# A change to a kernel

A Trainium2 kernel in raw Bass. Each change is traced through the code before it is run; then its result is given, and at the end why.

## The inputs

From the reference program:

~~~python
D_MODEL = 1024
BATCH = 1
SEQ = 512
DEPTH = 1
DEC_BATCH = 8
DEC_SEQ = 4
PAST_LEN = 1024
PAGE_SIZE = 128
HEAD_DIM = 64
N_Q_HEADS = 8
N_KV_HEADS = 2
Q_PER_KV = N_Q_HEADS // N_KV_HEADS
WINDOW = 128
ATTN_BLOCK = 128
ATTN_WIDTH = N_Q_HEADS * HEAD_DIM
KV_WIDTH = N_KV_HEADS * HEAD_DIM
CONV_WIDTH = D_MODEL // 4
CONV_K = 3
N_MEM = 256
N_MEM_HEADS = 4
MEM_WIDTH = N_MEM_HEADS * HEAD_DIM
MIX_WIDTH = ATTN_WIDTH + CONV_WIDTH + MEM_WIDTH
IN_WIDTH = ATTN_WIDTH + 2 * KV_WIDTH + 3 * CONV_WIDTH + MEM_WIDTH
N_EXPERTS = 32
TOP_K = 4
D_FF = D_MODEL
SWIGLU_LIMIT = 7.0
SWIGLU_ALPHA = 1.702
MOE_BLOCK = 128
EPS = 1e-5
ATTN_SCALE = HEAD_DIM ** -0.5
kernel_name = "hybrid_swa_shortconv_memxattn_moe_step"
_drawn_inputs = setup_inputs
def setup_inputs(seed: int = 0) -> dict:
    key = jax.random.key(seed)
    ks = jax.random.split(key, 24)
    f32 = jnp.float32
    win_len = min(WINDOW, PAST_LEN)
    def nrm(k, shape, scale):
        return jax.random.normal(k, shape, f32) * scale
    return {
        'x_prompt': nrm(ks[0], (BATCH, SEQ, D_MODEL), 1.0),
        'x_sample': nrm(ks[1], (DEC_BATCH, DEC_SEQ, D_MODEL), 1.0),
        'mem_prompt': nrm(ks[2], (BATCH, N_MEM, D_MODEL), 1.0),
        'cache_win_k': nrm(ks[3], (DEPTH, DEC_BATCH, win_len, N_KV_HEADS, HEAD_DIM), 1.0),
        'cache_win_v': nrm(ks[4], (DEPTH, DEC_BATCH, win_len, N_KV_HEADS, HEAD_DIM), 1.0),
        'state_conv': nrm(ks[5], (DEPTH, DEC_BATCH, CONV_K - 1, CONV_WIDTH), 1.0),
        'cache_mem_k': nrm(ks[6], (DEPTH, DEC_BATCH, N_MEM, N_MEM_HEADS, HEAD_DIM), 1.0),
        'cache_mem_v': nrm(ks[7], (DEPTH, DEC_BATCH, N_MEM, N_MEM_HEADS, HEAD_DIM), 1.0),
        'g_attn_norm': 1.0 + nrm(ks[8], (DEPTH, D_MODEL), 0.01),
        'w_in': nrm(ks[9], (DEPTH, D_MODEL, IN_WIDTH), D_MODEL ** -0.5),
        'conv_w': nrm(ks[10], (DEPTH, CONV_K, CONV_WIDTH), CONV_K ** -0.5),
        'attn_sinks': nrm(ks[11], (DEPTH, N_Q_HEADS), 0.5),
        'g_mem_norm': 1.0 + nrm(ks[12], (DEPTH, D_MODEL), 0.01),
        'w_mem_kv': nrm(ks[13], (DEPTH, D_MODEL, 2 * MEM_WIDTH), D_MODEL ** -0.5),
        'g_mix_out': 1.0 + nrm(ks[14], (DEPTH, MIX_WIDTH), 0.01),
        'w_out': nrm(ks[15], (DEPTH, MIX_WIDTH, D_MODEL), MIX_WIDTH ** -0.5),
        'g_ffn_norm': 1.0 + nrm(ks[16], (DEPTH, D_MODEL), 0.01),
        'w_router': nrm(ks[17], (DEPTH, D_MODEL, N_EXPERTS), D_MODEL ** -0.5),
        'b_router': nrm(ks[18], (DEPTH, N_EXPERTS), 0.01),
        'w_gate_up': nrm(ks[19], (DEPTH, N_EXPERTS, D_MODEL, 2 * D_FF), D_MODEL ** -0.5),
        'b_gate_up': nrm(ks[20], (DEPTH, N_EXPERTS, 2 * D_FF), 0.01),
        'w_down': nrm(ks[21], (DEPTH, N_EXPERTS, D_FF, D_MODEL), D_FF ** -0.5),
        'b_down': nrm(ks[22], (DEPTH, N_EXPERTS, D_MODEL), 0.01),
        'g_final': 1.0 + nrm(ks[23], (D_MODEL,), 0.01),
    }
def setup_inputs(seed=0):
    import zlib
    import numpy as np
    out = dict(_drawn_inputs(seed))
    spreads = {}
    factors = {'g_mem_norm': 2.885, 'b_gate_up': 8.0, 'b_down': 8.0, 'g_final': 5.795}
    for name, (base, spread) in spreads.items():
        noise = np.random.default_rng([zlib.crc32(name.encode()), seed]).standard_normal(out[name].shape)
        drawn = base * np.exp(spread * noise) if base else spread * noise
        out[name] = __import__('jax').numpy.asarray(drawn.astype(out[name].dtype))
    for name, factor in factors.items():
        out[name] = (out[name] * factor).astype(out[name].dtype)
    return out
~~~

## The kernel

This version passes the check below. Parts that the changes do not touch are left out, as marked.

~~~python
from contextlib import ExitStack
import numpy as np
import concourse.bass as bass
from concourse import mybir
F32 = mybir.dt.float32
F32R = mybir.dt.float32r
I32 = mybir.dt.int32
U32 = mybir.dt.uint32
ALU = mybir.AluOpType
ACT = mybir.ActivationFunctionType
AX = mybir.AxisListType
P = 128
# ... lines 13 to 21 left out
NE, TOPK = 32, 4
# ... lines 23 to 25 left out
ROWS = [P, P, P, P, NSM]
# ... lines 27 to 29 left out
EXTRA = 20
FROM_TABLE = 10
TOP_KEY = 32768
UB = 4
NCH = 6
CHW = 4096
HALVES = 2 * NCH
# ... lines 37 to 39 left out
assert NE % UB == 0 and EXTRA % UB == 0 and HALVES % HBUF == 0
BLOCKS = -(-NT // CAP)
assert EXTRA >= (NT * TOPK) // CAP
_C = {}
_n = 0
for _name, _w in (("ident", P), ("tri", P), ("ones", P), ("dist", 256), ("slot", CAP),
                  ("tokid", NTT), ("sel", 8), ("valid", NTT), ("iota", NE), ("blk", EXTRA),
# ... lines 47 to 50 left out
def constants():
# ... lines 52 to 77 left out
    put("blk", np.arange(EXTRA)[None, :])
# ... lines 79 to 82 left out
def build(nc, x_prompt, x_sample, mem_prompt, cache_win_k, cache_win_v, win_kT, mem_kT, cache_mem_v,
# ... lines 84 to 87 left out
    with ctx:
# ... lines 89 to 98 left out
        def sem(name):
            if name not in sems:
                sems[name] = ctx.enter_context(nc.semaphore(name))
            return sems[name]
# ... lines 103 to 128 left out
        eid_i = sb("eid_i", EXTRA + 1, I32)
# ... lines 130 to 196 left out
        NVC = NE + EXTRA + 2
# ... lines 198 to 207 left out
        nbig = max(NTT * TOPK, EXTRA) * NE
# ... lines 209 to 259 left out
        def counted(n):
            return n if isinstance(n, int) and n < FROM_TABLE else n - (NE - FROM_TABLE)
        def wait(eng, name, value):
            if not isinstance(value, int) or value > 0:
# ... lines 264 to 279 left out
        HALF_UNITS = [1 if kind in ("sswa", "smem") else 2 for kind, n, nh, w in UNITS]
# ... lines 281 to 324 left out
        def half_at(i, last):
            if i < HALVES:
                return (SEQ_LAST if last else SEQ)[i]
            return SEQ[i - HALVES][0] + 1, SEQ[i - HALVES][1]
        def place(n, i):
            return n * HALVES + (2 + i)
# ... lines 331 to 333 left out
        def _(sp):
# ... lines 335 to 407 left out
                    sp.wait_ge(sem("st_out"), 16 * N_OUT_STORES)
                    for q in range(3):
                        load_chunk(0, q)
                sp.wait_ge(sem("h_part"), 6 * (j + 1) if j < 4 else 26)
                if j + 2 < 4:
                    load_x(j + 2)
                sp.dma_start(y_tbl[j * P:j * P + ROWS[j], :], hrow[0:ROWS[j], j % 2, :]).then_inc(sem(f"st_h{j % 2}"), 16)
                sp.wait_ge(sem("hn_ready"), j + 1 if j < NTT - 1 else NTT + 1)
                sp.dma_start(hn_tbl[j * P:j * P + ROWS[j], :], hnr[0:ROWS[j], j % 2, :]).then_inc(sem(f"st_hn{j % 2}"), 16)
            sp.wait_ge(sem("lg_pe"), NTT)
            sp.wait_ge(sem("sq_pe"), NTT)
# ... lines 419 to 425 stand in the diff
            sp.wait_ge(sem("route_ready"), 1)
            flag = sp.value_load(flag_i[0:1, 0:1], min_val=0, max_val=1)
            def biases_in(m, expert, part):
                sp.wait_ge(sem("spare_bias_in"), m * 6 + (2 * part - 3))
                load_biases(expert, part)
            def refill(q, expert, used):
                sp.wait_ge(sem("w_used"), used)
                load_chunk(expert, q)
            def refills(n):
                for q in (1, 2):
                    refill(q, n + 1, n * HALVES + (2 * q + 2))
                biases_in(n + 1, n + 1, 2)
                for q in (3, 4):
                    refill(q, n + 1, n * HALVES + (2 * q + 2))
                biases_in(n + 2, n + 2, 0)
                refill(0, n + 2, n * HALVES + HALVES)
                biases_in(n + 2, n + 2, 1)
                refill(5, n + 1, n * HALVES + HALVES + 2)
# ... lines 444 to 446 left out
            for n in range(2 * UB):
                refills(n)
                if n == 2 * UB - 1:
                    sp.wait_ge(sem("table"), 16 * NTT * TOPK)
                    sp.dma_start(slot_sb[0:CAP], slot_tbl.rearrange("(s e) c -> s e c", e=NE)).then_inc(sem("ld_cst"), 16)
            with sp.Fori(2, NE // UB - 1) as it:
                for u in range(UB):
                    refills(it * UB + u)
# ... lines 455 to 457 left out
            for q in (1, 2):
                refill(q, n + 1, n * HALVES + (2 * q + 2))
            biases_in(n + 1, n + 1, 2)
            for q in (3, 4):
                refill(q, n + 1, n * HALVES + (2 * q + 2))
            refill(5, n + 1, n * HALVES + HALVES + 2)
# ... lines 464 to 473 left out
            sp.wait_ge(sem("w_used"), (NE - 1) * HALVES + 4)
# ... lines 475 to 478 left out
            with sp.If(flag > 0):
# ... lines 480 to 484 left out
                refill(0, e, n * HALVES + HALVES)
                refill(1, e, (NE - 1) * HALVES + 4)
                refill(2, e, (NE - 1) * HALVES + 6)
                with sp.Fori(0, EXTRA // UB) as it:
                    for u in range(UB):
                        n = it * UB + (NE + u)
                        e = sp.value_load(eid_i[0:1, bass.ds(it * UB + u, 1)], min_val=0, max_val=NE - 1)
                        refill(3, e, n * HALVES - 4)
                        refill(4, e, n * HALVES - 2)
                        f = sp.value_load(eid_i[0:1, bass.ds(it * UB + (u + 1), 1)], min_val=0, max_val=NE - 1)
                        refill(0, f, n * HALVES + 2)
                        biases_in(n + 1, f, 0)
                        refill(5, e, n * HALVES + 2)
                        refill(1, f, n * HALVES + 4)
                        refill(2, f, n * HALVES + 6)
                        biases_in(n + 1, f, 2)
                        biases_in(n + 1, f, 1)
                sp.wait_ge(sem("w_used"), (NE + EXTRA) * HALVES + 2)
                sp.wait_ge(sem("w_low"), (NE + EXTRA) * HALVES + 4)
                for q in range(2):
                    sp.wait_ge(sem(f"chunk{q}"), 16 * (NE + EXTRA + 1))
                sp.dma_start(gfin, g_final.rearrange("(a n) -> a n", a=1).broadcast_to([P, D])).then_inc(sem("ld_gf"), 16)
                sp.wait_ge(sem("scattered"), (NE + EXTRA - 1) * 16)
# ... lines 508 to 511 left out
        def _(pool):
# ... lines 513 to 537 left out
            def bias_rows(n, part):
                pool.wait_ge(sem(("ld_vec_bias0", "ld_mem0_bias1", "ld_mem1_bias2")[part]), n * 16 + 32)
                if not isinstance(n, int):
# ... lines 541 to 552 left out
            for j in range(1, NTT):
# ... lines 554 to 564 left out
                elif j == 2:
# ... lines 566 to 571 left out
            def slots(n, k):
                wait(pool, "info_pe", counted(n) - 1)
                nc.gpsimd.tensor_copy(rv[:, k % 2], rv_all[:, bass.ds(n, 1)].rearrange("p o j c -> p (o j) c")).then_inc(sem("rv_ready"), 1)
                pool.wait_ge(sem("rv_ready"), n)
            for par, n in ((0, 3), (1, 2)):
                pool.wait_ge(sem(f"st_hn{par}"), 16 * n)
            bound = pool.alloc_register("bound")
            pool.wait_ge(sem("eid_zero"), 1)
            none = pool.value_load(eid_i[0:1, EXTRA:EXTRA + 1], min_val=0, max_val=0)
            def table_rows(first, last):
                pool.wait_ge(sem("ld_gffn"), 32)
                pool.wait_ge(sem("slot_rows"), 1)
                pool.reg_add(bound, none, CAP * NE - 1)
                for i in range(first, last):
                    n = ROWS[i // TOPK]
                    nc.gpsimd.indirect_dma_start(
                        slot_tbl[:, :], bass.IndirectOffsetOnAxis(ap=slot_i[0:n, i:i + 1].bitcast(U32), axis=0),
                        slot_row[0:n, i, :], None, bounds_check=bound, oob_is_err=False).then_inc(sem("table"), 16)
            def table_slots(n, k):
                pool.wait_ge(sem("ld_cst"), 32)
                nc.gpsimd.tensor_copy(idx_i[0:CAP, k % UB:k % UB + 1], slot_sb[0:CAP, bass.ds(n, 1), 0])
                nc.gpsimd.tensor_copy(gcol[0:CAP, k % UB:k % UB + 1], slot_sb[0:CAP, bass.ds(n, 1), 1]).then_inc(sem("rv_ready"), 1)
                pool.wait_ge(sem("rv_ready"), n)
            def gather(n, k, table=False):
                if not table:
                    pool.wait_ge(sem("idx_ready"), counted(n) + 1)
                pool.reg_add(bound, none, NT - 1)
# ... lines 599 to 605 stand in the diff
                pool.reg_add(bound, none, NT - 1)
                nc.gpsimd.indirect_dma_start(
                    y_tbl[:, :], bass.IndirectOffsetOnAxis(ap=idx_i[0:CAP, (k - 1) % UB:(k - 1) % UB + 1].bitcast(U32), axis=0),
                    yrow[0:CAP, (k - 1) % 2, :], None,
                    bounds_check=bound, oob_is_err=False, compute_op=ALU.add).then_inc(sem("scattered"), 16)
            def head(m):
                if m:
                    slots(m, 0)
                    gather(m, 0)
                    for part in range(3):
                        bias_rows(m, part)
                slots(m + 1, 1)
# ... lines 618 to 635 stand in the diff
                    gather(n + 2, k + 2, table)
                if not last:
                    bias_rows(n + 1, 2)
# ... lines 639 to 645 stand in the diff
            pool.wait_ge(sem("route_ready"), 1)
            flag = pool.value_load(flag_i[0:1, 0:1], min_val=0, max_val=1)
            for par, n in ((0, 3), (1, 2)):
                pool.wait_ge(sem(f"st_h{par}"), 16 * n)
            for u in range(2 * UB):
                period(u, u)
            with pool.Fori(2, NE // UB - 1) as it:
                for u in range(UB):
                    period(it * UB + u, u, table=True)
            last_slots = bass.IndirectOffsetOnAxis(ap=idx_i[0:CAP, UB - 1:UB].bitcast(U32), axis=0)
            def rows_last(blocks, times):
                pool.wait_ge(sem("ld_gf"), 16 * times)
                pool.wait_ge(sem("scattered"), (blocks - 1) * 16)
                pool.reg_add(bound, none, NT - 1)
                nc.gpsimd.indirect_dma_start(yl[0:CAP, :], None, y_tbl[:, :], last_slots,
                                             bounds_check=bound, oob_is_err=False).then_inc(sem("ld_yl"), 16)
# ... lines 662 to 665 left out
            def last_store(times):
                pool.reg_add(bound, none, NT - 1)
# ... lines 668 to 671 left out
                nc.gpsimd.indirect_dma_start(y_out[:, :], last_slots, yl[0:CAP, :], None,
                                             bounds_check=bound, oob_is_err=False).then_inc(sem("st_last"), 16)
            for u in range(UB):
                period(NE - UB + u, u, u == UB - 1, u < 2, u == 2)
# ... lines 676 to 678 left out
            with pool.Else():
                head(NE)
                with pool.Fori(0, EXTRA // UB) as it:
                    for u in range(UB):
                        period(it * UB + (NE + u), u, overflow=True)
                rows_last(NE + EXTRA, 2)
                last_store(2)
        @block.scalar
        def _(ac):
# ... lines 688 to 736 left out
            def softmax_exp(i, part=0):
                kind, n, nh, w = UNITS[i]
                s, par, m = s_view(i), 8 * (i % 2), nh // HALF_UNITS[i]
                if part == 0:
# ... lines 741 to 743 left out
                    if kind in ("swa", "sswa"):
                        nc.scalar.activation(esum[:, par:par + nh], sarg[:, par:par + nh], ACT.Exp)
                for h in range(part * m, part * m + m):
                    src = s_psum(i)[:, h, :] if kind in ("mem", "smem") else s[:, h, :]
                    last = nc.scalar.activation(s[:, h, :], src, ACT.Exp, bias=negm[:, par + h:par + h + 1], scale=SCALE,
                                                accum_out=rsum[:, par + h:par + h + 1])
# ... lines 750 to 753 left out
            def probs_out(i, ks):
                kind, n, nh, w = UNITS[i]
                for k in ks:
# ... lines 757 to 760 left out
                    elif kind in ("mem", "smem"):
# ... lines 762 to 770 left out
            def attn_out(i):
# ... lines 772 to 775 left out
                elif kind == "mem":
                    nc.scalar.copy(zT[:, 6:8, n * P:(n + 1) * P], split(bank[:, 0:256], 2)).then_inc(sem("job_out"), 1)
                elif kind == "sswa":
# ... lines 779 to 904 left out
            def high_part(n, i, last=False):
                d, t = half_at(i, last)
                ac.wait_ge(sem(f"chunk{t // 2}"), n * 16 + 16 * (d + 1))
                wait(ac, "w_used", place(n, i) - (HBUF - 1))
                nc.scalar.copy(high_w(i), raw_w(t)).then_inc(sem("w_high"), 1)
            def y_rows(n, k, used):
                ac.wait_ge(sem("w_used"), used)
# ... lines 912 to 916 left out
            def gate_over(n, fh):
                ac.wait_ge(sem("w_used"), n * HALVES + 4 * fh + 4)
# ... lines 919 to 930 left out
            def bias_seed(n, q):
                ac.wait_ge(sem("bias_cast"), n * 6 + (q + 1))
                if q < 4 and (not isinstance(n, int) or n > 0):
# ... lines 934 to 966 left out
            def period(n, k, last=False):
                for i in range(10 if last else HALVES):
                    if i == 0 and (not isinstance(n, int) or n > 0):
                        y_rows(n, k, n * HALVES + 2)
                    if i == 2:
                        gate_over(n, 0)
                        gate_sigmoid(n, 0)
                    if i == 6:
                        gate_over(n, 1)
                        if not last:
                            x_high(n + 1)
                        gate_sigmoid(n, 1)
                    if not last or i + 3 < 10:
                        high_part(n, i + 3, last)
                    if i == 3:
                        bias_seed(n, 4)
                        bias_seed(n, 5)
                    if last and i == 5:
                        row_squares(2, 1)
                    if last and i == 6:
                        row_squares(3, 1)
                        row_squares(4, 1)
                    if last and i == 7:
                        act_high(n, 1)
                        row_squares(0, 1)
                        row_squares(1, 1)
                    if i == 4:
                        act_high(n, 0)
                    if i == 6 and not last:
                        bias_seed(n + 1, 0)
                    if i == 8 and not last:
                        act_high(n, 1)
                    if i >= 9 and not last:
                        bias_seed(n + 1, i - 8)
            ac.wait_ge(sem("lg_pe"), NTT)
            ac.wait_ge(sem("sq_pe"), NTT)
            for par, n in ((0, 3), (1, 2)):
                ac.wait_ge(sem(f"st_h{par}"), 16 * n)
                ac.wait_ge(sem(f"st_hn{par}"), 16 * n)
# ... lines 1006 to 1010 left out
            for u in range(2 * UB):
                period(u, u)
            with ac.Fori(2, NE // UB - 1) as it:
                for u in range(UB):
                    period(it * UB + u, u)
            for u in range(UB):
                period(NE - UB + u, u, u == UB - 1)
# ... lines 1018 to 1022 left out
            with ac.Else():
                ac.wait_ge(sem("w_used"), NE * HALVES)
                head(NE)
                with ac.Fori(0, EXTRA // UB) as it:
                    for u in range(UB):
                        period(it * UB + (NE + u), u)
# ... lines 1029 to 1037 left out
        def _(dv):
# ... lines 1039 to 1104 left out
            def scores(i):
                kind, n, nh, w = UNITS[i]
                s, par = s_view(i), 8 * (i % 2)
# ... lines 1108 to 1116 left out
                elif kind == "sswa":
# ... lines 1118 to 1120 left out
                if kind in ("swa", "sswa"):
                    sk = slice(0, 8) if kind == "swa" else slice(8, 10)
                    link(v.tensor_tensor(mx[:, 0:nh], mx[:, 0:nh], sink8[:, sk], ALU.max))
                    link(v.tensor_scalar(negm[:, par:par + nh], mx[:, 0:nh], -SCALE, None, ALU.mult))
                    v.tensor_tensor(sarg[:, par:par + nh], negm[:, par:par + nh], sink[:, sk], ALU.add).then_inc(sem("negm_ready"), 1)
                else:
                    v.tensor_scalar(negm[:, par:par + nh], mx[:, 0:nh], -SCALE, None, ALU.mult).then_inc(sem("negm_ready"), 1)
# ... lines 1128 to 1177 left out
            def square_sums(j):
                n, par = ROWS[j], j % 2
                dv.wait_ge(sem("sq_ready"), j + 1)
                wait(dv, "sq_pe", j - 1)
                v.tensor_reduce(sqs[:, par, 0, 0:n], sq[:, 0:4, 0:n].rearrange("p t n -> p n t"), AX.X, ALU.add)
                v.tensor_reduce(sqs[:, par, 1:3, 0:n], sq[:, 4:8, 0:n].rearrange("p (c t) n -> p c n t", c=2), AX.X, ALU.add).then_inc(sem("sq_sums"), 1)
# ... lines 1184 to 1194 left out
            def h_parts(j, xs):
                n, par = ROWS[j], j % 2
                if xs[0] == 0:
                    dv.wait_ge(sem("rs3_ready"), j + 1)
                    dv.wait_ge(sem(f"ld_xr{par}"), 16 * (j // 2 + 1))
                    wait(dv, f"st_h{par}", 16 * (j // 2))
                for x in xs:
# ... lines 1202 to 1205 left out
                    v.scalar_tensor_tensor(
                        out=hrow[0:n, par, cols], in0=ring_bank("part", j, x)[0:n, :], scalar=rs3[0:n, j * 3 + part:j * 3 + part + 1],
                        in1=xr[0:n, par, cols] if x % 3 == 0 else hrow[0:n, par, cols], op0=ALU.mult, op1=ALU.add).then_inc(sem("h_part"), 1)
# ... lines 1209 to 1218 left out
            def h_norm(j):
                n, par = ROWS[j], j % 2
# ... lines 1221 to 1223 left out
                v.scalar_tensor_tensor(out=hnr[0:n, par, :], in0=hrow[0:n, par, :], scalar=rsh[0:n, j:j + 1], in1=gffn[0:n],
                                       op0=ALU.mult, op1=ALU.mult).then_inc(sem("hn_ready"), 1)
            def h_norm_half(j, half):
                n, par, cols = ROWS[j], j % 2, slice(half * 512, (half + 1) * 512)
                dv.wait_ge(sem("rsh_ready"), j + 1)
                v.scalar_tensor_tensor(out=hnr[0:n, par, cols], in0=hrow[0:n, par, cols], scalar=rsh[0:n, j:j + 1], in1=gffn[0:n, cols],
# ... lines 1230 to 1279 left out
            v.memset(eid_i[:, EXTRA:EXTRA + 1], 0).then_inc(sem("eid_zero"), 1)
# ... lines 1281 to 1372 left out
            def hot_slots(n, k):
                wait(dv, "info_pe", counted(n) - 1)
                v.tensor_tensor(hot[:, k % 2], c_("slot").rearrange("p (o s) -> p o s", o=1).broadcast_to([P, NTT, CAP]),
                                posm[:, :, bass.ds(n, 1)].broadcast_to([P, NTT, CAP]), ALU.is_equal).then_inc(sem("hot_ready"), 1)
            def slot_info(n, k, again=True):
                dv.wait_ge(sem("info_pe"), counted(n) + 1)
                wait(dv, "scattered", n * 16 - 48)
                info = banks[6][0:CAP, 416:420]
                if again:
                    v.tensor_scalar(idx_i[0:CAP, k % UB:k % UB + 1], info[:, 0:1], float(NT), None, ALU.add).then_inc(sem("idx_ready"), 1)
                v.tensor_reduce(gcol[0:CAP, k % UB:k % UB + 1], info[:, 2:4], AX.X, ALU.add).then_inc(sem("gcol_ready"), 1)
# ... lines 1384 to 1412 left out
            with dv.If(flag > 0):
                for par, n in ((0, 3), (1, 2)):
                    dv.wait_ge(sem(f"st_hn{par}"), 16 * n)
# ... lines 1416 to 1428 left out
                sel, tmp, shf = (b[:, 0:EXTRA * NE].rearrange("p (i e) -> p i e", e=NE) for b in (big1, big2, big3))
                for i in range(EXTRA):
# ... lines 1431 to 1436 left out
                one = wk[:, 7, 0:EXTRA]
                link(v.tensor_reduce(one, sel, AX.X, ALU.add))
                link(v.tensor_scalar(one, one, -1.0, None, ALU.add))
                for j in range(NTT):
                    pj, gj = posm[:, j, NE:NE + EXTRA], gate[:, j, NE:NE + EXTRA]
                    pe_ = posm[:, j:j + 1, 0:NE].broadcast_to([P, EXTRA, NE])
# ... lines 1443 to 1446 left out
                    link(v.tensor_tensor(tmp, gate[:, j:j + 1, 0:NE].broadcast_to([P, EXTRA, NE]), sel, ALU.mult))
                    link(v.tensor_reduce(gj, tmp, AX.X, ALU.add))
                for i in range(EXTRA):
                    link(v.tensor_tensor(tmp[:, i, :], sel[:, i, :], c_("iota"), ALU.mult))
                link(v.tensor_reduce(one, tmp, AX.X, ALU.add))
                link(v.tensor_copy(eid_i[:, 0:EXTRA], one))
                link(gate_parts(P, 0, NTT, NE, NE + EXTRA))
                skipped = chain[0] - c0
            with dv.Else():
                v.memset(eid_i[:, 0:EXTRA], 0).then_inc(sem("dve_chain"), skipped)
# ... lines 1457 to 1467 left out
            def clip_up(n, fh):
                dv.wait_ge(sem("w_used"), n * HALVES + 4 * fh + 4)
                wait(dv, "act_pe", n * 2 + (fh - 1))
                v.tensor_scalar(up[0:CAP, fh, :], banks[2 * fh + 1][0:CAP, :], LIMIT, -LIMIT, ALU.min, ALU.max).then_inc(sem("up_ready"), 1)
            def swiglu(n, fh):
                m = n * 2 + fh
                u, g = up[0:CAP, fh, :], sg[0:CAP, fh, :]
                dv.wait_ge(sem("sig_ready"), m + 1)
                v.scalar_tensor_tensor(out=g, in0=banks[2 * fh][0:CAP, :], scalar=LIMIT, in1=g, op0=ALU.min, op1=ALU.mult).then_inc(sem("glu_made"), 1)
                dv.wait_ge(sem("glu_made"), m + 1)
                dv.wait_ge(sem("up_ready"), m + 1)
                v.scalar_tensor_tensor(out=u, in0=u, scalar=1.0, in1=g, op0=ALU.add, op1=ALU.mult).then_inc(sem("glu_ready"), 1)
            def head(m):
                if m:
                    for i in (10, 11):
# ... lines 1483 to 1499 stand in the diff
                v.tensor_scalar(ssf[0:n, j:j + 1], ssf[0:n, j:j + 1], 1.0 / D, EPS, ALU.mult, ALU.add).then_inc(sem("ssf_ready"), 1)
            def row_scale(j, times):
                n = ROWS[j]
                dv.wait_ge(sem("rsf_ready"), NTT * (times - 1) + ROW_ORDER.index(j) + 1)
                v.scalar_tensor_tensor(out=yf[0:n, j, :], in0=yf[0:n, j, :], scalar=rsf[0:n, j:j + 1], in1=gfin[0:n],
                                       op0=ALU.mult, op1=ALU.mult).then_inc(sem("yf_ready"), 1)
            def row_weights(j, times):
                dv.wait_ge(sem("ld_gf"), 16 * times)
                dv.wait_ge(sem(f"ld_y{j}"), 16 * times)
                v.tensor_tensor(yg[j], yf[:, j, :], gfin, ALU.mult).then_inc(sem("yf_ready"), 1)
            def rows_final(times):
# ... lines 1511 to 1515 left out
            def last_rows(times):
                dv.wait_ge(sem("ld_yl"), 16 * times)
                dv.wait_ge(sem("w_used"), NE * HALVES + (times - 1) * (EXTRA * HALVES + 2))
                if times == 1:
                    dv.wait_ge(sem("rv_ready"), NE - 1)
                for half in range(2):
                    cols = slice(half * 512, (half + 1) * 512)
                    v.scalar_tensor_tensor(out=yl[0:CAP, cols], in0=banks[4 + half][0:CAP, :], scalar=gcol[0:CAP, UB - 1:UB], in1=yl[0:CAP, cols],
                                           op0=ALU.mult, op1=ALU.add).then_inc(sem("yl_sum"), 1)
                dv.wait_ge(sem("ssl_raw"), 2)
                v.scalar_tensor_tensor(out=ssl[0:CAP, 0:1], in0=ssl[0:CAP, 0:1], scalar=EPS, in1=ssl[0:CAP, 1:2],
                                       op0=ALU.add, op1=ALU.add).then_inc(sem("ssl_ready"), 1)
# ... lines 1528 to 1534 stand in the diff
                        clip_up(n, 0)
                    if i == 6:
                        clip_up(n, 1)
                        if not last:
                            x_low(n + 1)
                    if i == (7 if last else 9):
                        act_low(n, 1)
# ... lines 1542 to 1553 stand in the diff
                        table_tops()
                    if isinstance(n, int) and n == 1 and i in (1, 4, 7, 10):
                        table_gates(i // 3)
                    if i == 2:
                        swiglu(n, 0)
                    if i == 4:
                        act_low(n, 0)
                    if i == 6:
                        swiglu(n, 1)
                    if last and i == 6:
                        row_means(2, 1)
                        row_weights(0, 1)
                        row_weights(1, 1)
            head(0)
            for u in range(2 * UB):
                period(u, u)
            with dv.Fori(2, NE // UB - 1) as it:
                for u in range(UB):
                    period(it * UB + u, u, table=True)
            for u in range(UB):
                period(NE - UB + u, u, u == UB - 1, u < 2, u == 2)
            rows_final(1)
            with dv.If(flag == 0):
                last_rows(1)
            with dv.Else():
                dv.wait_ge(sem("w_used"), NE * HALVES)
# ... lines 1580 to 1587 stand in the diff
                row_means(3, 2)
                row_means(4, 2)
                rows_final(2)
                last_rows(2)
        @block.tensor
        def _(pe):
            mm, tr = nc.tensor.matmul, nc.tensor.transpose
            def spare(count, bank, tile):
                for _ in range(count):
                    mm(bank[:, 0:P], tile, tile, start=True, stop=True)
            pe.wait_ge(sem("spare_bias_in"), 1)
            spare(8, banks[7], kvr[:, 0, 0:P])
# ... lines 1600 to 1651 left out
            def scores(i):
# ... lines 1653 to 1664 left out
                elif kind == "mem":
# ... lines 1666 to 1668 left out
                    elif n == 1:
# ... lines 1670 to 1676 left out
                elif kind == "sswa":
# ... lines 1678 to 1699 left out
            def probs_T(i, ks):
# ... lines 1701 to 1706 left out
                for k in ks:
# ... lines 1708 to 1715 left out
                    elif kind == "mem":
                        for x in range(4):
                            last = tr(bank[:, x * P:(x + 1) * P], s[:, k * 2 + x // 2, (x % 2) * P:(x % 2 + 1) * P], ident)
                    elif kind == "sswa":
# ... lines 1720 to 1727 left out
            def values(i):
# ... lines 1729 to 1738 left out
                elif kind == "mem":
# ... lines 1740 to 1744 left out
                elif kind == "sswa":
# ... lines 1746 to 1823 left out
            def router_rows(j):
                n, par = ROWS[j], j % 2
                pe.wait_ge(sem("h_part"), 6 * (j + 1) if j < NTT - 1 else 6 * j + 2)
                for half in range(2):
                    bank = ring("hT", j, half)
                    for k in range(4):
                        kk = half * 4 + k
                        last = tr(bank[:, k * P:k * P + n], hrow[0:n, par, kk * P:(kk + 1) * P], ident[0:n, 0:n])
                    last.then_inc(sem("hT_pe"), 1)
            def router(j):
                n, par = ROWS[j], j % 2
                pe.wait_ge(sem("hT_ready"), 3 * j + 2)
                bank = ring("hT", j, 2)
                for t in range(2):
                    for g in range(4):
                        last = mm(bank[g * NE:(g + 1) * NE, 0:n], wr[:, 4 * t + g, :], hnT[:, par, 4 * t + g, 0:n], start=(t == 0), stop=(t == 1))
# ... lines 1840 to 1968 left out
            router(NTT - 1)
            places(NTT - 2)
            router_sums(NTT - 1)
            spare(4, banks[1], ident)
            places(NTT - 1)
            spare(3, banks[1], ident)
            def info(n, k):
                pe.wait_ge(sem("hot_ready"), counted(n) + 1)
                pe.wait_ge(sem("rv_ready"), n)
                wait(pe, "gcol_ready", counted(n))
                for j in range(NTT):
# ... lines 1980 to 1988 stand in the diff
                    for q in range(4):
                        kk = half * 4 + q
                        last = tr(x_bank(half)[:, q * CAP:(q + 1) * CAP], xg[0:CAP, k % 2, kk * P:(kk + 1) * P], ident[0:CAP, 0:CAP])
                    last.then_inc(sem("xg_pe"), 1)
            def act_rows(n, fh, overflow=False):
                pe.wait_ge(sem("glu_ready"), n * 2 + (fh + 1))
# ... lines 1995 to 2001 stand in the diff
            def products(bank, high, low, wh, wl, stop):
                mm(bank, high, wh, start=False, stop=False, skip_group_check=True)
                mm(bank, low, wh, start=False, stop=False, skip_group_check=True)
                return mm(bank, high, wl, start=False, stop=stop, skip_group_check=True)
            def gate_up(n, i, last, k):
                d, t = half_at(i, last)
                q = t // 2
                bank = banks[q][0:CAP, :]
                if t % 2 == 0:
                    pe.wait_ge(sem("spare_bias_in"), (n + d) * 6 + (q + 2))
                pe.wait_ge(sem("w_low"), place(n, i) + 1)
                wh, wl = split(high_w(i), 4), split(low_w(t), 4)
# ... lines 2014 to 2016 left out
                ins.then_inc(sem("w_used"), 1)
            def down(n, i, last, middle=None):
# ... lines 2019 to 2021 left out
                    pe.wait_ge(sem("act_low"), n * 2 + (f0 // 4 + 1))
                pe.wait_ge(sem("w_low"), place(n, i) + 1)
                wh, wl = split(high_w(i), 2), split(low_w(t), 2)
                for c in range(2):
                    for dh in range(2):
                        cols = slice(dh * 512, (dh + 1) * 512)
                        ins = products(banks[4 + dh][0:CAP, :], aH[:, f0 + c, :], aL[:, f0 + c, :], wh[:, c, cols], wl[:, c, cols],
                                       f0 + c == KD - 1)
                    if c == 0 and middle:
                        act_rows(n, 1)
                ins.then_inc(sem("w_used"), 1)
# ... lines 2033 to 2043 stand in the diff
                gate_up(n, 2, last, k)
                gate_up(n, 3, last, k)
                gate_up(n, 4, last, k)
                act_rows(n, 0, overflow)
                gate_up(n, 5, last, k)
                if not last:
                    x_rows(n + 1, k + 1)
                pe.wait_ge(sem("spare_bias_in"), n * 6 + 7)
                down(n, 6, last)
                down(n, 7, last, middle=last)
                if not last:
                    pe.wait_ge(sem("x_low"), n * 2 + 4)
# ... lines 2056 to 2063 stand in the diff
            for j in range(NTT):
                last = mm(banks[6][0:CAP, 416:418], hot[:, 0, j, :], rv_all[:, 0, j, 0:2], start=(j == 0), stop=(j == NTT - 1))
            last.then_inc(sem("pos_pe"), 1)
            spare(5, banks[1], ident)
            pe.wait_ge(sem("gates_ready"), 3)
            pe.wait_ge(sem("idx_ready"), 1)
            for j in range(NTT):
                last = mm(banks[6][0:CAP, 416:420], hot[:, 0, j, :], rv_all[:, 0, j, :], start=(j == 0), stop=(j == NTT - 1))
            last.then_inc(sem("info_pe"), 1)
            spare(8, banks[1], ident)
            pe.wait_ge(sem("route_ready"), 1)
            flag = pe.value_load(flag_i[0:1, 0:1], min_val=0, max_val=1)
# ... lines 2076 to 2079 left out
            for u in range(2 * UB):
                period(u, u)
            with pe.Fori(2, NE // UB - 1) as it:
                for u in range(UB):
                    period(it * UB + u, u, table=True)
            for u in range(UB):
                period(NE - UB + u, u, u == UB - 1, u < 2, u == 2)
            with pe.If(flag > 0):
                head(NE)
                with pe.Fori(0, EXTRA // UB) as it:
                    for u in range(UB):
                        period(it * UB + (NE + u), u, overflow=True)
# ... lines 2092 to 2133 left out
~~~

## The check

Each version is built for the chip and then run in the instruction-level simulator with its race detector on. The run must end, and the outputs must be finite and agree with the reference within bounds. A version can fail by a data race, a semaphore race, a deadlock, NaN or inf, wrong values, a read of memory that it has not written, or a refusal by the build. The simulator fills memory that was never written with NaN and refuses most reads of bytes that still belong to an earlier tile.

## Change 1, to the kernel above

~~~diff
--- before.py
+++ after.py
@@ -419,7 +419,7 @@
             for par, n in ((0, 3), (1, 2)):
                 sp.wait_ge(sem(f"st_h{par}"), 16 * n)
                 sp.wait_ge(sem(f"st_hn{par}"), 16 * n)
-            sp.wait_ge(sem("gathered"), 16)
+            sp.wait_ge(sem("gathered0"), 16)
             sp.wait_ge(sem("group_pe"), 2)
             for q in range(3, 6):
                 load_chunk(0, q)
@@ -599,7 +599,7 @@
                 nc.gpsimd.indirect_dma_start(
                     xg[0:CAP, k % 2, :], None, hn_tbl[:, :],
                     bass.IndirectOffsetOnAxis(ap=idx_i[0:CAP, k % UB:k % UB + 1].bitcast(U32), axis=0),
-                    bounds_check=bound, oob_is_err=False).then_inc(sem("gathered"), 16)
+                    bounds_check=bound, oob_is_err=False).then_inc(sem(f"gathered{k % 2}"), 16)
             def scatter(n, k):
                 pool.wait_ge(sem("yrow_ready"), n * 2)
                 wait(pool, "scattered", n * 16 - 16)
@@ -618,18 +618,22 @@
                 wait(pool, "w_used", (m - 1) * HALVES + 9)
                 gather(m + 1, 1)
                 if not m:
+                    slots(2, 2)
                     bias_rows(1, 0)
             def period(n, k, last=False, table=False, bare=False, overflow=False):
                 old = not (last or table or bare)
-                if old:
+                if overflow:
                     slots(n + 2, k)
+                elif old and n < FROM_TABLE - 3:
+                    slots(n + 3, k + 3)
                 if not isinstance(n, int) or n > 0:
                     scatter(n, k)
                 if not last:
                     if overflow:
                         bias_rows(n + 1, 0)
                     bias_rows(n + 1, 1)
-                    pool.wait_ge(sem("w_used"), n * HALVES + 9)
+                    if old and isinstance(n, int) and 2 <= n < 7:
+                        table_rows(4 * (n - 2), 4 * (n - 2) + 2)
                 if table:
                     table_slots(n + 2, k + 2)
                 if old or table:
@@ -639,7 +643,7 @@
                 if old and not overflow or table:
                     bias_rows(n + 2, 0)
                 if old and isinstance(n, int) and 2 <= n < 7:
-                    table_rows(4 * (n - 2), 4 * (n - 1))
+                    table_rows(4 * (n - 2) + 2, 4 * (n - 1))
             gather(0, 0)
             pool.wait_ge(sem("gates_ready"), 3)
             head(0)
@@ -1483,17 +1487,20 @@
                         low_part(m - 1, i, True)
                 if not m:
                     slot_info(0, 0, again=False)
+                    hot_slots(1, 1)
                     low_part(m - 1, 10, True)
+                    slot_info(1, 1)
+                    hot_slots(2, 2)
                 else:
                     hot_slots(m, 0)
                     slot_info(m, 0)
-                hot_slots(m + 1, 1)
+                    hot_slots(m + 1, 1)
                 x_low(m)
                 if not m:
                     low_part(m - 1, 11, True)
                 low_part(m - 1, 12, True)
                 low_part(m - 1, 13, True)
-                slot_info(m + 1, 1)
+                slot_info(m + 1 if m else 2, 1 if m else 2)
             def row_means(j, times):
                 n = ROWS[j]
                 dv.wait_ge(sem("ssf_raw"), 7 * (times - 1) + ROW_ORDER.index(j) + 1)
@@ -1528,7 +1535,7 @@
                 dv.wait_ge(sem("rsl_ready"), 1)
                 v.scalar_tensor_tensor(out=yl[0:CAP, :], in0=yl[0:CAP, :], scalar=rsl[0:CAP, 0:1], in1=gfin[0:CAP],
                                        op0=ALU.mult, op1=ALU.mult).then_inc(sem("yl_ready"), 1)
-            def period(n, k, last=False, table=False, bare=False):
+            def period(n, k, last=False, table=False, bare=False, overflow=False):
                 old = not (last or table or bare)
                 for i in range(10 if last else HALVES):
                     if i == 2:
@@ -1542,12 +1549,16 @@
                     if last and i == 7:
                         row_means(3, 1)
                         row_means(4, 1)
-                    if i == 10 and old:
+                    if i == 10 and overflow:
                         slot_info(n + 2, k + 2)
+                    elif i == 10 and old and n < FROM_TABLE - 3:
+                        slot_info(n + 3, k + 3)
                     if not last or i + 2 < 10:
                         low_part(n, i + 2, last)
-                    if i == 0 and old:
+                    if i == 0 and overflow:
                         hot_slots(n + 2, k)
+                    elif i == 0 and old and n < FROM_TABLE - 3:
+                        hot_slots(n + 3, k + 3)
                     if isinstance(n, int) and n == 0 and i == 4:
                         table_keys()
                     if isinstance(n, int) and n == 0 and i == 8:
@@ -1580,8 +1591,9 @@
                 head(NE)
                 with dv.Fori(0, EXTRA // UB) as it:
                     for u in range(UB):
-                        period(it * UB + (NE + u), u)
-                dv.wait_ge(sem("gathered"), (NE + EXTRA + 2) * 16)
+                        period(it * UB + (NE + u), u, overflow=True)
+                for par in range(2):
+                    dv.wait_ge(sem(f"gathered{par}"), (NE + EXTRA + 2) * 8)
                 row_means(2, 2)
                 row_weights(0, 2)
                 row_weights(1, 2)
@@ -1980,9 +1992,9 @@
                     last = mm(banks[6][0:CAP, 416:420], hot[:, k % 2, j, :], rv[:, k % 2, j, :], start=(j == 0), stop=(j == NTT - 1))
                 last.then_inc(sem("info_pe"), 1)
             def x_rows(n, k):
-                pe.wait_ge(sem("gathered"), n * 16 + 16)
+                pe.wait_ge(sem(f"gathered{k % 2}"), n * 8 + (16 - 8 * (k % 2)))
                 if isinstance(n, int) and n in (0, NE):
-                    pe.wait_ge(sem("gcol_ready"), counted(n) + 1)
+                    pe.wait_ge(sem("gcol_ready"), counted(n) + (1 if n else 2))
                 if not isinstance(n, int) or n > 0:
                     pe.wait_ge(sem("act_low"), n * 2 - (0 if isinstance(n, int) and n == NE else 1))
                 for half in range(2):
@@ -1995,7 +2007,7 @@
                 if fh == 0 and overflow:
                     pe.wait_ge(sem("gcol_ready"), counted(n + 2))
                 elif fh == 0:
-                    pe.wait_ge(sem("gcol_ready"), min(n + 2, FROM_TABLE) if isinstance(n, int) else FROM_TABLE)
+                    pe.wait_ge(sem("gcol_ready"), min(n + 3, FROM_TABLE) if isinstance(n, int) else FROM_TABLE)
                 for q in range(4):
                     last = tr(banks[6 + fh][:, q * CAP:(q + 1) * CAP], up[0:CAP, fh, q * P:(q + 1) * P], ident[0:CAP, 0:CAP])
                 last.then_inc(sem("act_pe"), 1)
@@ -2033,11 +2045,13 @@
             def head(m):
                 if m:
                     info(m, 0)
+                else:
+                    info(1, 1)
                 x_rows(m, 0)
                 pe.wait_ge(sem("x_low"), m * 2 + 2)
                 gate_up(m - 1, 10, True, 0)
                 gate_up(m - 1, 11, True, 0)
-                info(m + 1, 1)
+                info(m + 1 if m else 2, 1 if m else 2)
             def period(n, k, last=False, table=False, bare=False, overflow=False):
                 gate_up(n, 0, last, k)
                 gate_up(n, 1, last, k)
@@ -2056,8 +2070,10 @@
                     gate_up(n, 8, last, k + 1)
                     act_rows(n, 1)
                     gate_up(n, 9, last, k + 1)
-                    if not (table or bare):
+                    if overflow:
                         info(n + 2, k)
+                    elif not (table or bare) and n < FROM_TABLE - 3:
+                        info(n + 3, k + 3)
                 down(n, 8 if last else 10, last)
                 down(n, 9 if last else 11, last)
             pe.wait_ge(sem("hot_ready"), 1)
~~~

### Trace

**Step 1. Hunks in order.**
- SP: the wait on `gathered` becomes `gathered0` >= 16.
- Pool `gather`: the increment goes to `gathered{k % 2}`; buffer `xg[k % 2]`.
- Pool `head(0)`: adds `slots(2, 2)` (`rv[0]`, `rv_ready`).
- Pool `period`: non-overflow slots run three ahead while n < 7; the wait `w_used` >= 12n+9 is removed; half of `table_rows` moves before the gather.
- DVE `head(0)`: order is slot_info 0, hot 1, slot_info 1, hot 2, later slot_info 2 (`hot`, `idx_i`, `gcol`, bank 6).
- DVE `period`: hot_slots and slot_info run three ahead, two in overflow; the final gathered wait becomes two waits.
- PE: new thresholds in `x_rows` and `act_rows`; info(1), info(2) in `head(0)`; info(n+3) in `period`.

**Step 2. Do the parity counts match?** `x_rows` waits `n * 8 + (16 - 8 * (k % 2))`.
- n=0: 16 on gathered0. n=1: 16 on gathered1. n=2: 32. n=3: 32. n=32: 272 = 17·16, the even blocks 0..32.
- Calls use (n+1, k+1), and n, k keep equal parity because UB = 4.
- The overflow end waits 54·8 = 432 = 27·16 per parity. Blocks 0..53 are gathered, 27 of each.

The Trainium skill (DMA page) warns that two DMAs in flight on one semaphore can fill each other's count. That needs gather(n+2) in flight before gather(n) has landed, so it depends on step 3. Whether a left-out line still waits on `gathered` cannot be seen.

**Step 3. What now protects `xg`, with the `w_used` wait gone?** gather(n+2) overwrites the slot that x_rows(n) reads. PE runs x_rows(n) in period n-1, or in head for n=0 and n=32.
- n=0: no scatter is issued. gather(2, 2) waits `idx_ready` >= 3. The initial slot_info(0) has `again=False`, but PE already waits for an earlier `idx_ready` 1; slot_info(1) makes 2 and slot_info(2) makes 3. slot_info(2) waits `info_pe` >= 3, and info(2) follows x_rows(0) on PE. Matmuls complete in order, so the read is finished.
- n=5: `idx_ready` >= 8 comes from slot_info(7), after info(7) in PE period 4, itself after x_rows(5).
- n=8 with `table=True`: there is no idx wait. But scatter(8) waits `yrow_ready` >= 16, and y_rows waits `w_used` >= 98, the end of PE period 7, past x_rows(8).
- n=32: `idx_ready` >= counted(34)+1 = 13 follows info(34), after x_rows(32).

The earlier gather of the same parity has therefore landed and been consumed each time, which also settles step 2's sharing question.

**Step 4. Did the removed wait protect the bias rows?** `bias_rows(n+1, 2)` waits its load. SP issues that load after `spare_bias_in` >= 6(n+1)+1, the same value PE uses as "seeds 4, 5 of n are done". Part 0 of n+2 has 6n+9 and part 1 of n+1 has 6n+5, each after the preceding seeds. The body of `bias_rows` is left out; the printed waits order the reuse through the loads.

**Step 5. `head(0)` by hand.**
- Pool: gather(0), slots(1) gives rv_ready 1, gather(1) waits `idx_ready` 2.
- DVE: slot_info(0) gives gcol 1; hot_slots(1) gives hot_ready 2.
- PE info(1, 1) needs hot_ready 2, rv_ready 1, gcol 1: all available. info_pe becomes 2.
- DVE slot_info(1): gcol 2, idx 2. Pool continues to slots(2, 2): needs info_pe 1, gives rv_ready 2.
- hot_slots(2, 2) rewrites `hot[0]` after info_pe >= 1, when the initial info product has read it.
- PE x_rows(0) waits gcol 2, then info(2, 2) needs hot 3, rv 2, gcol 2. slot_info(2) gives gcol 3.

No cycle: info(1) comes before x_rows on PE and needs no low part. Whether hot[1] overlays an older buffer is in left-out lines.

**Step 6. Bank 6 collisions.** info writes columns 416:420 of bank 6 and DVE reads them. The skill's PSUM page makes any same-bank overlap of two engines an error.
- After info(1), the next bank 6 writer could be x_rows(0); `x_bank` is unseen, but the wait rose to gcol 2, so the DVE read is done.
- After info(2), act_rows(0, 0) waits min(3, 10) = 3.
- After info(n+3) in period n, act_rows(n+1, 0) waits min(n+4, 10), including slot_info(n+3).
- n=6 makes info(9); act_rows(7, 0) waits 10. n=7 issues no info.
- Before info(n+3), x_rows(n+1) has waited `act_low` 2n+1 and PE has waited `x_low` 2n+4, so readers of transposes there are past.

**Step 7. Are `rv` and `hot` free three ahead?** Both have two slots. Block n+3 reuses block n+1's. slots and hot_slots wait `info_pe` >= n+2, which covers info(0)..info(n+1). For n=0 that is 2, reached by info(1). rv_ready: period 0 reaches 3, period 6 reaches 9, and the first table block gives 10 and waits 10.

**Step 8. Are `idx_i` and `gcol` free three ahead?** Four slots; block n+3 takes block n-1's. That is exactly what scatter(n) reads in Pool period n. slot_info(n+3) waits `scattered` >= (n+3)·16-48 = 16n, blocks 0..n-1. n=0 skips legitimately; n=1 waits 16. The completed scatter also implies y_rows has used `gcol`. table_slots(10) at n=8 takes block 6's slot: scatter(8) first waits `scattered` >= 112, seven blocks, so 6 is included.

Does this tighter wait form a loop? DVE period n, i=10 needs scatter(n), which needs y_rows at ACT period n, i=0, which needs w_used 12n+2, the end of PE period n-1. Pool first does slots(n+3), needing info_pe n+2, already made. Nothing there needs DVE beyond i=10 of period n.

**Step 9. `table_rows` split.** Period 2 issues rows 0..1 and then 2..3; period 6 ends at 20 = NTT·TOPK. `table` still totals 320. Each call and each gather resets `bound`. The first half now waits `slot_rows` earlier; table_gates runs in DVE period 1, whose gathers were issued in Pool periods before 2. The issuer of `ld_gffn` 32 is left out.

**Step 10. Symbolic n and overflow.** `n < FROM_TABLE - 3` is reached only when neither overflow, table nor bare holds, so n is an integer. DVE `period` gains `overflow` and its caller passes it. Before overflow, info_pe, hot_ready, idx_ready and gcol_ready are all 10, as `counted(32)` = 10 assumes. Overflow act_rows waits 12 for n=32, from slot_info(32) and (33).

**Step 11. Weighing.** No printed line yields a fault. The riskiest new access is gather(2, 2) into `xg[0]` without the `w_used` wait, closed by `pool.wait_ge(sem("idx_ready"), counted(n) + 1)` through info(2) after x_rows(0). Remaining risk lies in unseen overlays and unseen waits. The forecast is a pass.

Verdict before the run: it passes the check (chance of passing: 84 in 100).

### Result

The version passed the check.

## Why change 1 passed

A near version failed with a semaphore race:

~~~text
SemaphoreRace: Pool (I-1686) increments semaphore 142:gathered from 160 to 176 and is not ordered after PE (I-13318)'s wait for it >= 160, which can be met by Pool (I-1625) (incremented it to 160) and also by this update: on hardware the wait may pass after either.
~~~

From that version to this one (the hunks that bear on the fault; 10 others are left out):

~~~diff
--- before.py
+++ after.py
@@ -420,5 +420,5 @@
                 sp.wait_ge(sem(f"st_h{par}"), 16 * n)
                 sp.wait_ge(sem(f"st_hn{par}"), 16 * n)
-            sp.wait_ge(sem("gathered"), 16)
+            sp.wait_ge(sem("gathered0"), 16)
             sp.wait_ge(sem("group_pe"), 2)
             for q in range(3, 6):
@@ -600,5 +600,5 @@
                     xg[0:CAP, k % 2, :], None, hn_tbl[:, :],
                     bass.IndirectOffsetOnAxis(ap=idx_i[0:CAP, k % UB:k % UB + 1].bitcast(U32), axis=0),
-                    bounds_check=bound, oob_is_err=False).then_inc(sem("gathered"), 16)
+                    bounds_check=bound, oob_is_err=False).then_inc(sem(f"gathered{k % 2}"), 16)
             def scatter(n, k):
                 pool.wait_ge(sem("yrow_ready"), n * 2)
@@ -1580,6 +1592,7 @@
                 with dv.Fori(0, EXTRA // UB) as it:
                     for u in range(UB):
-                        period(it * UB + (NE + u), u)
-                dv.wait_ge(sem("gathered"), (NE + EXTRA + 2) * 16)
+                        period(it * UB + (NE + u), u, overflow=True)
+                for par in range(2):
+                    dv.wait_ge(sem(f"gathered{par}"), (NE + EXTRA + 2) * 8)
                 row_means(2, 2)
                 row_weights(0, 2)
@@ -1980,7 +1993,7 @@
                 last.then_inc(sem("info_pe"), 1)
             def x_rows(n, k):
-                pe.wait_ge(sem("gathered"), n * 16 + 16)
+                pe.wait_ge(sem(f"gathered{k % 2}"), n * 8 + (16 - 8 * (k % 2)))
                 if isinstance(n, int) and n in (0, NE):
-                    pe.wait_ge(sem("gcol_ready"), counted(n) + 1)
+                    pe.wait_ge(sem("gcol_ready"), counted(n) + (1 if n else 2))
                 if not isinstance(n, int) or n > 0:
                     pe.wait_ge(sem("act_low"), n * 2 - (0 if isinstance(n, int) and n == NE else 1))
~~~

The rule comes from the message and from the skill's DMA page: an increment that a wait does not count must be ordered after that wait or after the increments that the wait counts, because two DMAs in flight can fill each other's count.

In the near version, `sem("gathered")` served every gather. PE's wait for 160 is 9·16+16, so it is `x_rows(9)` in PE period 8. The increment to 160 is gather(9); the one to 176 is gather(10), in Pool's first table period. That gather has no `idx_ready` wait. The `scatter(8)` before it waits for `scattered` 112 and `yrow_ready` 16; the latter is reached through `w_used` 98, the end of PE period 7, which is before `x_rows(9)`.

The passing kernel was protected by `pool.wait_ge(sem("w_used"), n * HALVES + 9)`: 105 at n=8, the first `down` after `x_rows(9)`. Change 1 removes it. The near version's `period` is not printed, but with that wait gather(10) would be ordered after `x_rows(9)`, so the message implies that it is missing there too.

Now `then_inc(sem(f"gathered{k % 2}"), 16)` puts gather(10) on the other counter. `x_rows(9)` waits for `gathered1` 80, from blocks 1, 3, 5, 7 and 9. The next increment there, gather(11), follows `scatter(9)` and `w_used` 110, which come after `x_rows(9)`. Running three ahead makes the split needed earlier too: info(n+2) now precedes `x_rows(n+1)`.

The trace in hindsight. The forecast was right. Steps 2 and 3 decided it: the parity counts, and each same-parity gather ordered behind the earlier block's `x_rows`. They do not say that a shared counter would race at gather(10).

Step 6 is false in "any same-bank overlap of two engines an error": the PSUM page's unit is the same bank and the same 32-partition quadrant. Its closure by `gcol_ready` stands.

Step 4 rested on the left-out body of `bias_rows`, step 5 on the unseen layout of `hot`, step 6 on the unseen `x_bank`, and step 9 on the unseen issuer of `ld_gffn`. The pass settles these doubts, and the one about a left-out `gathered` wait, for the simulator only; a run on the chip is not run.

To carry over. When a wait that held back the issue of a later DMA is removed, check each wait on that DMA's completion semaphore: the next increment of the same semaphore must be ordered after that wait or after the increments that it counts, or use another semaphore, above all in periods that take a different path, such as the table ones here.
